# A change to a kernel

A Trainium2 kernel in raw Bass. Each change is traced through the code before it is run; then its result is given, and at the end why.

## The inputs

From the reference program:

~~~python
D_MODEL = 1024
BATCH = 1
SEQ = 512
DEPTH = 1
GRID_W = 64
N_HEADS = 8
HEAD_DIM = 64
ATTN_WIDTH = N_HEADS * HEAD_DIM
CONV_WIDTH = D_MODEL // 2
CONV_K = 3
WIN_ROWS_MAX = 8
WIN_COLS = 16
Q_COL_BLOCK = 16
KEY_COL_SPAN = 32
D_FF = 4 * D_MODEL
EPS = 1e-6
NEG_INF = -1e30
PROJ_SPLITS = [ATTN_WIDTH, ATTN_WIDTH, ATTN_WIDTH, CONV_WIDTH, CONV_WIDTH, CONV_WIDTH, D_MODEL]
PROJ_WIDTH = 3 * ATTN_WIDTH + 3 * CONV_WIDTH + 2 * D_MODEL
DEPTH_2 = 2
N_A_LAYERS = DEPTH_2 // 2
N_B_LAYERS = DEPTH_2 - N_A_LAYERS
D_FF_2 = 2816
RMS_EPS = 1e-6
RWKV_HEAD = 64
RWKV_HEADS = D_MODEL // RWKV_HEAD
DECAY_LORA = 64
AAA_LORA = 64
GATE_LORA = 128
GN_EPS = 64e-5
ATT_HEAD = 64
Q_HEADS = D_MODEL // ATT_HEAD
KV_HEADS = 4
GROUP = Q_HEADS // KV_HEADS
WINDOW = 128
BLOCK = 128
KV_WIDTH = KV_HEADS * ATT_HEAD
MASK_VALUE = -1e30
_drawn_inputs = setup_inputs
def setup_inputs(seed=0):
    out = dict(first_inputs(seed))
    for name, value in second_inputs(seed + 1).items():
        if name != "x":
            out[name + "_2"] = value
    return out
def setup_inputs(seed=0):
    import zlib
    import numpy as np
    out = dict(_drawn_inputs(seed))
    spreads = {}
    factors = {'q_norm_g': 8.0,
     'k_norm_g': 8.0,
     'rwkv_w1_2': 8.0,
     'rwkv_w2_2': 8.0,
     'rwkv_gn_b_2': 3.492,
     'attn_b_q_2': 8.0}
    for name, (base, spread) in spreads.items():
        noise = np.random.default_rng([zlib.crc32(name.encode()), seed]).standard_normal(out[name].shape)
        drawn = base * np.exp(spread * noise) if base else spread * noise
        out[name] = __import__('jax').numpy.asarray(drawn.astype(out[name].dtype))
    for name, factor in factors.items():
        out[name] = (out[name] * factor).astype(out[name].dtype)
    return out
~~~

## The kernel

This version passes the check below. Parts that the changes do not touch are left out, as marked.

~~~python
from contextlib import ExitStack
import numpy as np
from concourse import mybir
from concourse.alu_op_type import AluOpType as ALU
F32 = mybir.dt.float32
F32R = mybir.dt.float32r
ACT = mybir.ActivationFunctionType
AX_X = mybir.AxisListType.X
P = 128
T = 512
D = 1024
NT = D // P
SLAB = 2048
# ... lines 14 to 19 left out
FFN_CHUNKS = (8, 8, 6)
# ... lines 21 to 31 left out
FIRST = {}
_n = 0
for _name, _k in _PARTS:
    FIRST[_name] = _n
    _n += _k
SLABS = _n
VEC = {}
# ... lines 39 to 43 left out
    VEC[_name] = _v
    _v += _k
NVEC = _v
# ... lines 47 to 81 left out
    r, cc = np.divmod(np.arange(P), 16)
# ... lines 83 to 88 left out
        key = NA_KEY0[j] + kc
# ... lines 90 to 98 left out
def build(nc, x_in, stream, vec_in, cst_in, spread_in, restart_in, bias_in, mask_in, swa_in,
          x_out):
    ctx = ExitStack()
    with ctx:
# ... lines 103 to 106 left out
        w_raw = sb("w_raw", [P, 2, SLAB])
        w_hi = sb("w_hi", [P, 2, SLAB], F32R)
        w_lo = sb("w_lo", [P, 2, SLAB], F32R)
        x = sb("x_res", [P, NT, T])
        ybuf = sb("ybuf", [P, NT, T + 2])
        work = sb("work", [P, 24, T])
        scratch = sb("scratch", [P, 4, T])
        vecs = sb("vecs", [P, NVEC])
# ... lines 115 to 118 left out
        small = sb("small", [P, 32])
        area = sb("area", [P, 32, T])
        base = nc.sbuf_base - 32 * T * 4
        act_hi = nc.alloc_sbuf_tensor_at("act_hi", [P, NT, T], F32R, offset=base)
        act_lo = nc.alloc_sbuf_tensor_at("act_lo", [P, NT, T], F32R, offset=base + 8 * T * 4)
        hid_hi = nc.alloc_sbuf_tensor_at("hid_hi", [P, NT, T], F32R, offset=base + 16 * T * 4)
        hid_lo = nc.alloc_sbuf_tensor_at("hid_lo", [P, NT, T], F32R, offset=base + 24 * T * 4)
        ps = ctx.enter_context(nc.psum_tensor("ps", [P, 8, 512], F32))
        spill = nc.dram_tensor("spill", [8, P, NT, T], F32).ap()
        R_, K_, V_, LW_, A_, G_, Y_, BON_ = range(8)
        S = {n: sem(n) for n in (
# ... lines 130 to 136 stand in the diff
            "branch_made", "merged_made", "conv_done", "out_stored",
            "t_made", "mix_made", "mix_hi", "mix_lo", "lora_mm", "lora_lo", "lora_out", "spilled",
            "duo_loaded", "duo_vec", "kk_sq", "kk_sum", "kk_max", "kk_root", "kk_recip", "act_prep",
            "dve_prep", "job0_mm", "job1_mm", "job0_out", "job1_out",
# ... lines 141 to 147 stand in the diff
        def c(name, a=0, n=None, p0=0, p1=P):
            n = n if n is not None else {"ident": 128, "ones": 128, "blk64": 128, "blk1": 128, "sel": 16}.get(name, 64)
            return cst[p0:p1, CST[name] + a:CST[name] + a + n]
        def vec(name, k=0):
            return vecs[:, VEC[name] + k:VEC[name] + k + 1]
        def pairs(t):
            return t[:, :, 0:T].rearrange("p (a b) t -> p a b t", b=2)
        def banks(a, n=2):
            return ps[:, a:a + n, :]
# ... lines 157 to 161 left out
        def u_now(k):
            return ybuf[:, k, 1:T + 1]
# ... lines 164 to 168 left out
        NORMS = ["first", "mlp"]
# ... lines 170 to 177 left out
        NORM = {n: i for i, n in enumerate(NORMS)}
        PRE = [n for n in NORMS if not n.endswith("post")]
# ... lines 180 to 191 stand in the diff
        for f in range(4):
            for cn, n in enumerate(FFN_CHUNKS):
                PAIR_STEPS[f"ffn{f}_{cn}"] = _h
                _h += n // 2
        STEPS = (16, 32)
        IN_R, IN_K, IN_V, IN_LW, IN_A = (work[:, 2 * n:2 * n + 2, :] for n in range(5))
        TMP = {}
# ... lines 199 to 225 left out
        for j, (name, lhs, rhs, _) in enumerate(JOBS):
# ... lines 227 to 252 left out
        def _(sp):
# ... lines 254 to 260 left out
            with sp.Fori(1, SLABS // 2) as i:
                for s in range(2):
                    sp.wait_ge(S["lo_made"], i * 2 + (s - 1))
# ... lines 264 to 278 stand in the diff
            def slab_start(first, i, s):
# ... lines 280 to 303 stand in the diff
                    for k in range(4):
                        a = k * 512 + m * 128
                        wh, wl = w_hi[:, s, a:a + 128], w_lo[:, s, a:a + 128]
                        out = ps[:, 4 * s + m, :]
                        mm(out, wh, hi[:, k0 + k, :], start=(k == 0), stop=False)
# ... lines 309 to 336 stand in the diff
                    if t < steps:
                        g = g0 + t
# ... lines 339 to 383 left out
                pe.sem_inc(S["pe_waited"], 1)
            def chunk_of(tile):
                return lambda a, b, n: tile[a:b, 64 * n:64 * n + 64]
            def rwkv_duo(g):
# ... lines 388 to 410 left out
                for n in range(NCH):
# ... lines 412 to 442 left out
                    part(1, at, ch("XT"), lambda a, b, q: rhs_sb[a:b, 64 * q:64 * q + 64], True, True).then_inc(S["sa_mm"], 1)
                    pe.wait_ge(S["sa_out"], g * NCH + (n + 1))
                    waited()
# ... lines 446 to 453 stand in the diff
                mm(ps[0:16, 4, :], c("sel", 16 * j), scratch[:, j % 2, :], start=(j == 0), stop=(j == 7)).then_inc(S["qk_sum"], 1)
            pe.wait_ge(S["qk_recip"], 1)
            pe.wait_ge(S["spread_loaded"], 16)
            for j in range(8):
                if j >= 2:
                    pe.wait_ge(S["qk_done"], j - 1)
                mm(ps[:, 6 + j % 2, :], spread[0:16, 128 * j:128 * j + 128], rows16, start=True, stop=True).then_inc(S["qk_bcast"], 1)
            pe.wait_ge(S["qk_done"], 8)
            attention(0, na_q, na_k, None)
            for s in range(2):
                pe.wait_ge(S["branch_made"], 1)
# ... lines 465 to 478 stand in the diff
                pe.wait_ge(S["mix_lo"], NT * (j + 1))
                for k in range(NT):
                    a = k * 256 + col
                    wh, wl = w_hi[:, 0, a:a + 128], w_lo[:, 0, a:a + 128]
# ... lines 483 to 488 left out
            for j in range(24):
# ... lines 490 to 493 left out
                wh, wl = w_hi[:, 1, a:a + 128], w_lo[:, 1, a:a + 128]
# ... lines 495 to 519 left out
            mm(ps[0:16, 6, :], c("sel", 16 * 7), scratch[:, 1, :], start=False, stop=True).then_inc(S["gn_sum"], 1)
            pe.wait_ge(S["gn_recip"], 1)
            for m in range(NT):
                if m >= 2:
# ... lines 524 to 537 stand in the diff
                for a in range(2):
                    inst = nc.tensor.transpose(ps[:, 4 + b // 2, 256 * (b % 2) + 128 * a:256 * (b % 2) + 128 * a + 128],
                                               work[:, 22 + a, 128 * b:128 * b + 128], c("ident"))
            inst.then_inc(S["vtok_mm"], 1)
# ... lines 542 to 549 stand in the diff
            af = nc.scalar.activation
            def hi_next(first, i, s):
                act.wait_ge(raw_loaded[1 - s], (i + (first // 2 + s + 1 if s else first // 2 + 1)) * 16)
# ... lines 553 to 571 stand in the diff
                if end:
                    one(count // 2 - 1, 0)
                    one(count // 2 - 1, 1, more=False)
# ... lines 575 to 617 stand in the diff
                    if t < steps:
                        g = g0 + t
# ... lines 620 to 626 left out
                        for h in range(2):
                            inst = af(p_buf[:, t % 2, h, :], p_buf[:, t % 2, h, :], ACT.Exp,
                                      bias=small[:, 12 + 2 * (t % 2) + h:13 + 2 * (t % 2) + h],
# ... lines 630 to 653 left out
            def mix(j, wait):
                dst = hid_hi if j in (1, 4) else act_hi
                for k in range(NT + 1):
                    if k < NT:
# ... lines 658 to 660 left out
                        af(scratch[:, k % 2, :], u_now(k), ACT.Copy, scale=omu[:, NT * MIX[j] + k:NT * MIX[j] + k + 1]).then_inc(S["t_made"], 1)
                    if k == 0:
                        wait()
                    if k:
                        e = NT * j + k - 1
# ... lines 666 to 675 stand in the diff
                act.wait_ge(S["lora_mm"], 1)
                af(work[0:64, 0, :], ps[0:64, 0, :], ACT.Tanh)
                act.wait_ge(S["lora_mm"], 2)
                nc.scalar.copy(work[64:128, 1, :], ps[64:128, 1, :])
                act.wait_ge(S["slab_mm"], n0 + 1)
# ... lines 681 to 722 left out
                af(rows16b, rows16, ACT.Sqrt).then_inc(S["gn_root"], 1)
                for m in range(NT + 1):
                    if m < NT:
                        act.wait_ge(S["gn_scaled"], m + 1)
                        af(work[:, m, :], work[:, m, :], ACT.Identity, scale=vec("gn_g", m), bias=vec("gn_b", m)).then_inc(S["gn_affine"], 1)
# ... lines 728 to 736 stand in the diff
                    act.dma_start(tile, pairs(spill[row])[:, g]).then_inc(S["duo_loaded"], 16)
                act.wait_ge(S["duo_vec"], g + 1)
                act.wait_ge(S["duo_loaded"], g * 80 + 80)
                for q in range(2):
                    nc.scalar.activation(scratch[:, q, :], IN_K[:, q, :], ACT.Square, scale=duo_vec[:, q:q + 1]).then_inc(S["kk_sq"], 1)
# ... lines 742 to 762 left out
                act.dma_start(pairs(spill[Y_])[:, g], y_sb).then_inc(S["spilled"], 16)
                act.dma_start(pairs(spill[BON_])[:, g], bonus_sb).then_inc(S["spilled"], 16)
            act.wait_ge(S["consts_loaded"], 32)
# ... lines 766 to 787 stand in the diff
            act.wait_ge(S["conv_done"], 1)
            act.dma_start(spread[0:16, :], spread_in).then_inc(S["spread_loaded"], 16)
            attention(0, None)
            act.wait_ge(S["branch_made"], 1)
            def branch(i, s, dst):
                nc.scalar.copy(dst[:, 4 * s:4 * s + 4], ps[:, 4 * s:4 * s + 4, :]).then_inc(banks_free[s], 1)
# ... lines 794 to 839 stand in the diff
        def _(dve):
            tt = nc.vector.tensor_tensor
# ... lines 842 to 901 stand in the diff
                    else:
                        slabs(first, 4, add_to(ybuf))
                post(f"ffn{f}_post", 0.5)
            def attention(a, heads_bias):
                g0, steps = 16 * a, STEPS[a]
# ... lines 907 to 931 left out
            def rwkv_dve():
# ... lines 933 to 943 stand in the diff
                    if j == 3:
                        dve.wait_ge(banks_free[0], FIRST["lora"] // 2 + 1)
                        copy(hid_hi[:, 0:3, :], work[:, 0:3, :])
                        dve.drain()
# ... lines 948 to 995 left out
            def duo_dve(g):
# ... lines 997 to 1055 left out
                for n in range(NCH):
                    dve.wait_ge(S["rhs_mm"], g * NCH + (n + 1))
                    copy(rhs_sb, ps[:, 0, 0:128]).then_inc(S["rhs_out"], 1)
                    dve.wait_ge(S["st_mm"], g * NCH + (n + 1))
                    dve.wait_ge(S["st_out1"], g * (NCH + 1) + (n + 2))
# ... lines 1061 to 1068 stand in the diff
            dve.wait_ge(S["bias_loaded"], 32)
# ... lines 1070 to 1081 stand in the diff
                ts(area[:, 16 + j, :], z[:, 0:T], vec("conv_w", j), None, ALU.mult)
                dve.drain()
# ... lines 1084 to 1117 left out
            dve.drain()
            for j in range(4):
                o = work[:, j, :].rearrange("p (j r c) -> p r j c", j=4, r=8)
                inst = tt(hid_lo[:, j, :].rearrange("p (r j c) -> p r j c", j=4, r=8), o,
# ... lines 1122 to 1139 stand in the diff
            for k in range(NT):
                dve.wait_ge(S["merged_hi"], k + 1)
# ... lines 1142 to 1169 stand in the diff
                inst = tt(act_lo[:, k, :], work[:, k, :], act_hi[:, k, :].bitcast(F32), ALU.subtract)
# ... lines 1171 to 1178 left out
def stream_of(a):
    out = np.zeros((SLABS, P, SLAB), np.float32)
    def put(name, w, width=256, tiles=None):
        kt = w.shape[0] // P
# ... lines 1183 to 1191 left out
    for cn in range(4):
# ... lines 1193 to 1197 left out
        for cn, n in enumerate(FFN_CHUNKS):
# ... lines 1199 to 1232 left out
    bias = np.stack([rpb[:, rel_r, rel_c[:, n, :]] for n in range(3)], 2).transpose(1, 0, 2, 3)
# ... lines 1234 to 1248 left out
~~~

## The check

Each version is built for the chip and then run in the instruction-level simulator with its race detector on. The run must end, and the outputs must be finite and agree with the reference within bounds. A version can fail by a data race, a semaphore race, a deadlock, NaN or inf, wrong values, a read of memory that it has not written, or a refusal by the build. The simulator fills memory that was never written with NaN and refuses most reads of bytes that still belong to an earlier tile.

## Change 1, to the kernel above

~~~diff
--- before.py
+++ after.py
@@ -130,7 +130,7 @@
             "consts_loaded", "x_loaded", "bias_loaded", "raw0_loaded", "raw1_loaded", "hi_made", "lo_made", "slab_mm",
             "banks0_free", "banks1_free",
             "sq_made", "sum_mm", "mean_made", "root_made", "diag_made", "rstd_mm", "u_made", "uhi_made", "ulo_made",
-            "post_done",
+            "t_scaled", "x_made", "sig_made", "gdiag_made", "grstd_mm",
             "gate_made", "hid_made", "tile_made",
             "qk_sq", "qk_sum", "qk_mean", "qk_root", "qk_recip", "qk_bcast", "qk_done",
             "at_s", "at_vblk", "at_vt", "at_max", "at_exp", "at_vtok", "at_p", "at_pt", "at_ptsb", "at_o", "at_osb",
@@ -141,7 +141,7 @@
             "rhs_mm", "rhs_out", "sa_mm", "sa_out", "st_mm", "st_out", "st_out1", "y_mm", "y_out",
             "gn_loaded", "gn_mean", "gn_d", "gn_sq", "gn_sum", "gn_var", "gn_root", "gn_recip", "gn_bcast",
             "gn_scaled", "gn_affine", "gn_gated", "gn_hi", "gn_lo", "swa_loaded", "vtok_mm", "vtok_out",
-            "pe_waited", "spread_loaded", "dve_free", "gate_made2", "merged_hi",
+            "pe_waited", "spread_loaded", "dve_free", "merged_hi",
         )}
         raw_loaded = (S["raw0_loaded"], S["raw1_loaded"])
         banks_free = (S["banks0_free"], S["banks1_free"])
@@ -180,12 +180,16 @@
         PRE_NO = {n: i for i, n in enumerate(PRE)}
         SPLIT_NO = {n: i for i, n in enumerate(n for n in PRE if n != "mixer0_pre")}
         POST_NO = {n: i for i, n in enumerate([n for n in NORMS if n.endswith("post")])}
+        def squares(name):
+            return work[:, 0:8, :] if name == "first" else work[:, 12:20, :]
+        AFTER_POST = {"ffn0_post": "lora", "mixer0_post": "ffn1_in0", "ffn1_post": "kv", "ffn2_post": "q2",
+                      "mixer1_post": "ffn3_in0"}
         GAIN = {"first": "norm1_g", "mlp": "norm2_g", "kv": "kv_norm_g",
                 "ffn0_pre": "norm_g0", "ffn0_post": "norm_g1", "mixer0_pre": "norm_g2", "mixer0_post": "norm_g3",
                 "ffn1_pre": "norm_g4", "ffn1_post": "norm_g5", "ffn2_pre": "norm_g6", "ffn2_post": "norm_g7",
                 "mixer1_pre": "norm_g8", "mixer1_post": "norm_g9", "ffn3_pre": "norm_g10", "ffn3_post": "norm_g11"}
         PAIR_STEPS = {}
-        _h = 1
+        _h = 0
         for cn in range(4):
             PAIR_STEPS[f"mlp{cn}"] = _h
             _h += 4
@@ -264,15 +268,25 @@
                     sp.dma_start(w_raw[:, s, :], stream[i * 2 + s]).then_inc(raw_loaded[s], 16)
         @block.gpsimd
         def _(pool):
+            tt = nc.gpsimd.tensor_tensor
+            def lo(n, s):
+                pool.wait_ge(S["hi_made"], n + 1)
+                tt(w_lo[:, s, :], w_raw[:, s, :], w_hi[:, s, :].bitcast(F32), ALU.subtract).then_inc(S["lo_made"], 1)
             def split(first, end):
-                if end <= first:
-                    return
-                with pool.Fori(first // 2, end // 2) as i:
-                    for s in range(2):
-                        pool.wait_ge(S["hi_made"], i * 2 + (s + 1))
-                        nc.gpsimd.tensor_tensor(w_lo[:, s, :], w_raw[:, s, :], w_hi[:, s, :].bitcast(F32),
-                                                ALU.subtract).then_inc(S["lo_made"], 1)
-            split(0, SLABS)
+                with pool.Fori(0, (end - first) // 2) as i:
+                    lo(i * 2 + first, 1)
+                    lo(i * 2 + (first + 1), 0)
+            lo(0, 0)
+            done = 1
+            for name, n in POST_NO.items():
+                end = FIRST[AFTER_POST[name]] + 1 if name in AFTER_POST else SLABS - 1
+                split(done, end)
+                done = end
+                if name not in AFTER_POST:
+                    lo(end, 1)
+                for k in range(NT):
+                    pool.wait_ge(S["t_scaled"], NT * n + k + 1)
+                    tt(x[:, k, :], x[:, k, :], work[:, k, :], ALU.add).then_inc(S["x_made"], 1)
         @block.tensor
         def _(pe):
             mm = nc.tensor.matmul
@@ -280,24 +294,47 @@
                 pe.wait_ge(S["lo_made"], i * 2 + (first + s + 1))
                 if first or not isinstance(i, int):
                     pe.wait_ge(banks_free[s], i + first // 2)
-            def slab(first, i, s, hi, lo, k0=0, kt=8):
+            def slab(first, i, s, hi, lo, kt=8, middle=None):
                 slab_start(first, i, s)
                 for m in range(2):
                     for k in range(kt):
-                        a = k * 256 + m * 128
-                        wh, wl = w_hi[:, s, a:a + 128], w_lo[:, s, a:a + 128]
-                        out = ps[:, 2 * s + m, :]
-                        mm(out, wh, hi[:, k0 + k, :], start=(k == 0), stop=False)
-                        mm(out, wh, lo[:, k0 + k, :], start=False, stop=False)
-                        inst = mm(out, wl, hi[:, k0 + k, :], start=False, stop=(k == kt - 1))
+                        inst = product(s, m, k, hi, lo, k == kt - 1)
+                    if m == 0 and middle is not None:
+                        middle()
                 inst.then_inc(S["slab_mm"], 1)
-            def slabs(first, count, hi, lo, kt=8):
-                if first == 0:
-                    for s in range(2):
-                        slab(0, 0, s, hi, lo)
-                with pe.Fori(1 if first == 0 else 0, count // 2) as i:
+            def product(s, m, k, hi, lo, end):
+                a = k * 256 + m * 128
+                wh, wl = w_hi[:, s, a:a + 128], w_lo[:, s, a:a + 128]
+                out = ps[:, 2 * s + m, :]
+                mm(out, wh, hi[:, k, :], start=(k == 0), stop=False)
+                mm(out, wh, lo[:, k, :], start=False, stop=False)
+                return mm(out, wl, hi[:, k, :], start=False, stop=end)
+            def slabs(first, count, hi, lo, kt=8, begin=0):
+                with pe.Fori(begin, count // 2) as i:
                     for s in range(2):
                         slab(first, i, s, hi, lo, kt=kt)
+            def pre_slabs(name, first, count):
+                slab_start(first, 0, 0)
+                for k in range(NT):
+                    pe.wait_ge(S["ulo_made"], NT * SPLIT_NO[name] + k + 1)
+                    for m in range(2):
+                        inst = product(0, m, k, act_hi, act_lo, k == NT - 1)
+                inst.then_inc(S["slab_mm"], 1)
+                for n in range(4):
+                    sums(name, n)
+                slab(first, 0, 1, act_hi, act_lo, middle=lambda: spread_rms(name))
+                if count > 2:
+                    slabs(first, count, act_hi, act_lo, begin=1)
+            def post_slabs(name, first, hi, lo, kt=8):
+                for i in range(2):
+                    for s in range(2):
+                        if i and s:
+                            sums(name, 0)
+                            sums(name, 1)
+                        slab(first, i, s, hi, lo, kt=kt)
+                sums(name, 2)
+                sums(name, 3)
+                spread_rms(name)
             def wide_slab(first, s, hi, lo, k0):
                 slab_start(first, 0, s)
                 for m in range(4):
@@ -309,28 +346,29 @@
                         mm(out, wh, lo[:, k0 + k, :], start=False, stop=False)
                         inst = mm(out, wl, hi[:, k0 + k, :], start=False, stop=(k == 3))
                 inst.then_inc(S["slab_mm"], 1)
-            def norm(name):
+            def sums(name, n):
                 r = NORM[name]
-                for k in range(NT):
-                    pe.wait_ge(S["sq_made"], NT * r + k + 1)
+                pe.wait_ge(S["sq_made"], 4 * r + n + 1)
+                for k in (2 * n, 2 * n + 1):
                     for t in range(4):
-                        inst = mm(ps[:, 4, t:t + 1], scratch[:, k % 2, 128 * t:128 * t + 128], c("mean", n=1),
+                        inst = mm(ps[:, 4, t:t + 1], squares(name)[:, k, 128 * t:128 * t + 128], c("mean", n=1),
                                   start=(k == 0 and t == 0), stop=(k == NT - 1), skip_group_check=True)
-                    inst.then_inc(S["sum_mm"], 1)
-                pe.wait_ge(S["diag_made"], r + 1)
+                inst.then_inc(S["sum_mm"], 1)
+            def spread_rms(name):
+                pe.wait_ge(S["diag_made"], NORM[name] + 1)
                 mm(ps[:, 5, :], c("ones"), scratch[:, 2, :], start=True, stop=True).then_inc(S["rstd_mm"], 1)
-            def pre(name):
-                norm(name)
-                pe.wait_ge(S["ulo_made"], NT * (SPLIT_NO[name] + 1))
-            def hidden(key, first, n, kt):
-                slabs(first, n, act_hi, act_lo)
-                pe.wait_ge(S["hid_made"], PAIR_STEPS[key] + kt // 2)
-                slabs(first + n, 4, hid_hi, hid_lo, kt=kt)
             def ffn(f):
-                pre(f"ffn{f}_pre")
                 for cn, kt in enumerate(FFN_CHUNKS):
-                    hidden(f"ffn{f}_{cn}", FIRST[f"ffn{f}_in{cn}"], kt, kt)
-                norm(f"ffn{f}_post")
+                    key, first = f"ffn{f}_{cn}", FIRST[f"ffn{f}_in{cn}"]
+                    if cn == 0:
+                        pre_slabs(f"ffn{f}_pre", first, kt)
+                    else:
+                        slabs(first, kt, act_hi, act_lo)
+                    pe.wait_ge(S["hid_made"], PAIR_STEPS[key] + kt // 2)
+                    if cn < 2:
+                        slabs(first + kt, 4, hid_hi, hid_lo, kt=kt)
+                    else:
+                        post_slabs(f"ffn{f}_post", first + kt, hid_hi, hid_lo, kt=kt)
             def attention(a, q_of, k_of, v_of):
                 g0, steps = 16 * a, STEPS[a]
                 for t in range(steps + 2):
@@ -446,8 +484,7 @@
                     part(2, at, ch("bT"), lambda a, b, q: sa_sb[a:b, 64 * q:64 * q + 64], False, True).then_inc(S["st_mm"], 1)
                     part(3 + n % 2, at, lambda a, b, q: sa_sb[a:b, 64 * q:64 * q + 64], ch("RbT"), False, True).then_inc(S["y_mm"], 1)
             pe.wait_ge(S["consts_loaded"], 32)
-            pre("first")
-            slabs(0, 12, act_hi, act_lo)
+            pre_slabs("first", 0, 12)
             pe.wait_ge(S["conv_done"], 1)
             for j in range(8):
                 pe.wait_ge(S["qk_sq"], j + 1)
@@ -465,14 +502,26 @@
                 wide_slab(FIRST["attn_branch"], s, hid_hi, hid_lo, 0)
             for s in range(2):
                 wide_slab(FIRST["conv_branch"], s, hid_hi, hid_lo, 4)
-            slabs(FIRST["gates"], 8, act_hi, act_lo)
+            def spread_again():
+                pe.wait_ge(banks_free[1], FIRST["gates"] // 2)
+                pe.wait_ge(S["gdiag_made"], 1)
+                mm(ps[:, 5, :], c("ones"), scratch[:, 2, :], start=True, stop=True).then_inc(S["grstd_mm"], 1)
+            slab(FIRST["gates"], 0, 0, act_hi, act_lo, middle=spread_again)
+            slab(FIRST["gates"], 0, 1, act_hi, act_lo)
+            slabs(FIRST["gates"], 8, act_hi, act_lo, begin=1)
             pe.wait_ge(S["merged_made"], 1)
             slabs(FIRST["w_o"], 4, act_hi, act_lo)
-            pre("mlp")
             for cn in range(4):
-                hidden(f"mlp{cn}", FIRST[f"mlp_in{cn}"], 4, 8)
+                if cn == 0:
+                    pre_slabs("mlp", FIRST["mlp_in0"], 4)
+                else:
+                    slabs(FIRST[f"mlp_in{cn}"], 4, act_hi, act_lo)
+                pe.wait_ge(S["hid_made"], PAIR_STEPS[f"mlp{cn}"] + 4)
+                slabs(FIRST[f"mlp_out{cn}"], 4, hid_hi, hid_lo)
             ffn(0)
-            norm("mixer0_pre")
+            for n in range(4):
+                sums("mixer0_pre", n)
+            spread_rms("mixer0_pre")
             n = FIRST["lora"]
             pe.wait_ge(S["lo_made"], n + 1)
             for j, (col, hi, lo) in enumerate(((0, act_hi, act_lo), (0, hid_hi, hid_lo), (128, act_hi, act_lo))):
@@ -524,14 +573,11 @@
                     pe.wait_ge(S["gn_scaled"], m - 1)
                 mm(ps[:, 4 + m % 2, :], spread[0:16, 128 * m:128 * m + 128], rows16, start=True, stop=True).then_inc(S["gn_bcast"], 1)
             pe.wait_ge(S["gn_lo"], NT)
-            slabs(FIRST["rwkv_o"], 4, act_hi, act_lo)
-            norm("mixer0_post")
+            post_slabs("mixer0_post", FIRST["rwkv_o"], act_hi, act_lo)
             ffn(1)
-            pre("kv")
-            slabs(FIRST["kv"], 2, act_hi, act_lo)
+            pre_slabs("kv", FIRST["kv"], 2)
             ffn(2)
-            pre("mixer1_pre")
-            slabs(FIRST["q2"], 4, act_hi, act_lo)
+            pre_slabs("mixer1_pre", FIRST["q2"], 4)
             for s in range(2):
                 pe.wait_ge(banks_free[s], FIRST["o2"] // 2)
             for b in range(4):
@@ -542,8 +588,7 @@
             pe.wait_ge(S["vtok_out"], 1)
             attention(1, swa_q, swa_k, swa_v)
             pe.wait_ge(S["branch_made"], 2)
-            slabs(FIRST["o2"], 4, act_hi, act_lo)
-            norm("mixer1_post")
+            post_slabs("mixer1_post", FIRST["o2"], act_hi, act_lo)
             ffn(3)
         @block.scalar
         def _(act):
@@ -553,19 +598,21 @@
                 if first + s or not isinstance(i, int):
                     act.wait_ge(S["slab_mm"], i * 2 + (first + s))
                 nc.scalar.copy(w_hi[:, 1 - s, :], w_raw[:, 1 - s, :]).then_inc(S["hi_made"], 1)
-            def slabs(first, count, body=None):
-                def one(i, s, more=True):
+            def slabs(first, count, body=None, head=None):
+                def one(i, s, more=True, head=None):
                     if more:
                         hi_next(first, i, s)
+                    if head is not None:
+                        head()
                     if body is not None:
                         act.wait_ge(S["slab_mm"], i * 2 + (first + s + 1))
                         body(i, s)
-                begin = first == 0
+                begin = 1 if head is not None else 0
                 end = first + count == SLABS
                 if begin:
-                    one(0, 0)
+                    one(0, 0, head=head)
                     one(0, 1)
-                if count // 2 - end:
+                if count // 2 - end > begin:
                     with act.Fori(begin, count // 2 - end) as i:
                         one(i, 0)
                         one(i, 1)
@@ -575,43 +622,50 @@
             def evacuated(end):
                 for s in range(2):
                     act.wait_ge(banks_free[s], end // 2)
-            def norm(name, src):
-                r = NORM[name]
-                posts = sum(n.endswith("post") for n in NORMS[:r])
-                if src is x_of and posts:
-                    act.wait_ge(S["post_done"], posts)
+            def root(name):
+                act.wait_ge(S["mean_made"], NORM[name] + 1)
+                af(small[:, 4:8], small[:, 0:4], ACT.Sqrt).then_inc(S["root_made"], 1)
+            def norm_of_x(name):
+                for n in range(4):
+                    af(pairs(squares(name))[:, n], pairs(x)[:, n], ACT.Square).then_inc(S["sq_made"], 1)
+                root(name)
+            def pre(name, free, x_ready):
+                act.wait_ge(S["slab_mm"], free)
                 for k in range(NT):
-                    if k >= 2 or r:
-                        act.wait_ge(S["sum_mm"], NT * r + k - 1 if k >= 2 else NT * r)
-                    af(scratch[:, k % 2, :], src(k), ACT.Square).then_inc(S["sq_made"], 1)
-                act.wait_ge(S["mean_made"], r + 1)
-                af(small[:, 4:8], small[:, 0:4], ACT.Sqrt).then_inc(S["root_made"], 1)
-            def pre(name, src):
-                norm(name, src)
-                for k in range(NT):
-                    act.wait_ge(S["u_made"], NT * PRE_NO[name] + k + 1)
-                    nc.scalar.copy(act_hi[:, k, :], work[:, k, :]).then_inc(S["uhi_made"], 1)
-            def x_of(k):
-                return x[:, k, :]
-            def y_of(k):
-                return ybuf[:, k, 0:T]
-            def ffn(f):
-                pre(f"ffn{f}_pre", x_of)
+                    x_ready(k)
+                    af(act_hi[:, k, :], x[:, k, :], ACT.Copy, scale=vec(GAIN[name], k)).then_inc(S["uhi_made"], 1)
+            def x_after(name):
+                return lambda k: act.wait_ge(S["x_made"], NT * POST_NO[name] + k + 1)
+            def x_after_slabs(first):
+                return lambda k: act.wait_ge(banks_free[k // 2 % 2], first // 2 + k // 4 + 1)
+            def post_slabs(name, first):
+                def square(i, s):
+                    act.wait_ge(banks_free[s], i + (first // 2 + 1))
+                    af(pairs(squares(name))[:, i * 2 + s], pairs(ybuf)[:, i * 2 + s], ACT.Square).then_inc(S["sq_made"], 1)
+                slabs(first, 4, square)
+                root(name)
+            def ffn(f, free, x_ready):
+                pre(f"ffn{f}_pre", free, x_ready)
                 for cn, n in enumerate(FFN_CHUNKS):
-                    def gate(i, s):
-                        if s == 0:
-                            act.wait_ge(S["hid_made"], i + PAIR_STEPS[f"ffn{f}_{cn}"])
-                            af(work[:, 8, :], ps[:, 0, :], ACT.Silu)
-                            af(work[:, 9, :], ps[:, 1, :], ACT.Silu).then_inc(banks_free[0], 1)
                     first = FIRST[f"ffn{f}_in{cn}"]
-                    with act.Fori(0, n // 2) as i:
+                    def silu(i):
+                        act.wait_ge(banks_free[0], i + (first // 2 + 1))
+                        af(work[:, 8:10, :], work[:, 8:10, :], ACT.Silu).then_inc(S["gate_made"], 1)
+                    begin = 0
+                    if cn == 0:
+                        hi_next(first, 0, 0)
+                        norm_of_x(f"ffn{f}_pre")
+                        silu(0)
+                        hi_next(first, 0, 1)
+                        begin = 1
+                    with act.Fori(begin, n // 2) as i:
                         hi_next(first, i, 0)
-                        act.wait_ge(S["slab_mm"], i * 2 + (first + 1))
-                        gate(i, 0)
+                        silu(i)
                         hi_next(first, i, 1)
-                    slabs(first + n, 4)
-                evacuated(FIRST[f"ffn{f}_out2"] + 4)
-                norm(f"ffn{f}_post", y_of)
+                    if cn < 2:
+                        slabs(first + n, 4)
+                    else:
+                        post_slabs(f"ffn{f}_post", first + n)
             def attention(a, exp_out):
                 g0, steps = 16 * a, STEPS[a]
                 for t in range(steps + 2):
@@ -666,10 +720,11 @@
                         act.wait_ge(S["mix_made"], e + 1)
                         nc.scalar.copy(dst[:, k - 1, :], scratch[:, 2 + (k - 1) % 2, :]).then_inc(S["mix_hi"], 1)
             def rwkv_act():
-                norm("mixer0_pre", x_of)
+                act.wait_ge(S["x_made"], NT * (POST_NO["ffn0_post"] + 1))
+                norm_of_x("mixer0_pre")
                 n0 = FIRST["lora"]
                 hi_next(n0, 0, 0)
-                act.wait_ge(S["u_made"], NT * (PRE_NO["mixer0_pre"] + 1))
+                act.wait_ge(S["u_made"], NT)
                 mix(0, lambda: None)
                 mix(1, lambda: None)
                 mix(2, lambda: act.wait_ge(S["lora_mm"], 1))
@@ -728,9 +783,7 @@
                     if m:
                         act.wait_ge(S["gn_gated"], m)
                         nc.scalar.copy(act_hi[:, m - 1, :], work[:, m - 1, :]).then_inc(S["gn_hi"], 1)
-                slabs(FIRST["rwkv_o"], 4)
-                evacuated(FIRST["rwkv_o"] + 4)
-                norm("mixer0_post", y_of)
+                post_slabs("mixer0_post", FIRST["rwkv_o"])
             def duo_act(g):
                 act.wait_ge(S["dve_free"], g + 1)
                 for tile, row in ((IN_LW, LW_), (IN_A, A_), (IN_K, K_), (IN_R, R_), (IN_V, V_)):
@@ -766,22 +819,15 @@
             act.wait_ge(raw_loaded[0], 16)
             nc.scalar.copy(w_hi[:, 0, :], w_raw[:, 0, :]).then_inc(S["hi_made"], 1)
             act.wait_ge(S["x_loaded"], 16)
-            pre("first", x_of)
-            def qkv(i, s):
-                nc.scalar.copy(pairs(work)[:, i * 2 + s], banks(2 * s)).then_inc(banks_free[s], 1)
-            slabs(0, 6, qkv)
-            def cb(i, s):
-                nc.scalar.copy(pairs(ybuf)[:, i * 2 + s], banks(2 * s)).then_inc(banks_free[s], 1)
-            slabs(6, 2, cb)
-            def cc(i, s):
-                nc.scalar.copy(ybuf[:, 4 + 2 * s:6 + 2 * s, 1:T + 1], banks(2 * s)).then_inc(banks_free[s], 1)
-            slabs(8, 2, cc)
-            slabs(10, 2)
+            for k in range(NT):
+                af(act_hi[:, k, :], x[:, k, :], ACT.Copy, scale=vec(GAIN["first"], k)).then_inc(S["uhi_made"], 1)
+            slabs(0, 12, head=lambda: norm_of_x("first"))
+            evacuated(6)
             for j in range(8):
                 if j >= 2:
                     act.wait_ge(S["qk_sum"], j - 1)
                 else:
-                    act.wait_ge(S["rstd_mm"], 1)
+                    act.wait_ge(S["conv_done"], 1)
                 af(scratch[:, j % 2, :], work[:, j, :], ACT.Square).then_inc(S["qk_sq"], 1)
             act.wait_ge(S["qk_mean"], 1)
             af(rows16b, rows16, ACT.Sqrt).then_inc(S["qk_root"], 1)
@@ -794,46 +840,37 @@
             slabs(FIRST["attn_branch"], 2, lambda i, s: branch(i, s, ybuf[:, :, 0:T]))
             slabs(FIRST["conv_branch"], 2, lambda i, s: branch(i, s, work))
             def gates(i, s):
-                act.wait_ge(S["gate_made2"], i * 2 + (s + 1))
-                af(scratch[:, 0:2, :], banks(2 * s), ACT.Sigmoid).then_inc(banks_free[s], 1)
+                act.wait_ge(banks_free[s], i + (FIRST["gates"] // 2 + 1))
+                af(scratch[:, 0:2, :], scratch[:, 0:2, :], ACT.Sigmoid).then_inc(S["sig_made"], 1)
             slabs(FIRST["gates"], 8, gates)
             for k in range(NT):
                 act.wait_ge(S["tile_made"], k + 1)
                 nc.scalar.copy(act_hi[:, k, :], ybuf[:, k, 0:T]).then_inc(S["merged_hi"], 1)
             slabs(FIRST["w_o"], 4)
-            evacuated(FIRST["w_o"] + 4)
-            pre("mlp", x_of)
+            pre("mlp", FIRST["mlp_in0"], x_after_slabs(FIRST["w_o"]))
             for cn in range(4):
-                def relu(i, s):
-                    act.wait_ge(S["hid_made"], i * 2 + (PAIR_STEPS[f"mlp{cn}"] + s))
-                    af(work[:, 8:10, :], banks(2 * s), ACT.Relu).then_inc(S["gate_made"], 1)
-                slabs(FIRST[f"mlp_in{cn}"], 4, relu)
+                slabs(FIRST[f"mlp_in{cn}"], 4, head=(lambda: norm_of_x("mlp")) if cn == 0 else None)
                 slabs(FIRST[f"mlp_out{cn}"], 4)
-            evacuated(FIRST["mlp_out3"] + 4)
-            ffn(0)
+            ffn(0, FIRST["mlp_out3"], x_after_slabs(FIRST["mlp_out3"]))
             rwkv_act()
-            ffn(1)
-            pre("kv", x_of)
-            def kv(i, s):
-                for m in range(2):
-                    inst = af(work[:, 20 + 2 * s + m, :], ps[:, 2 * s + m, :], ACT.Identity, bias=vec("b_kv", 2 * s + m))
-                inst.then_inc(banks_free[s], 1)
-            slabs(FIRST["kv"], 2, kv)
-            ffn(2)
-            pre("mixer1_pre", x_of)
-            act.dma_start(scratch[:, 3, :].rearrange("p (b k) -> p b k", b=2), swa_in).then_inc(S["swa_loaded"], 16)
-            slabs(FIRST["q2"], 4)
+            ffn(1, FIRST["ffn1_in0"], x_after("mixer0_post"))
+            pre("kv", FIRST["kv"], x_after("ffn1_post"))
+            slabs(FIRST["kv"], 2, head=lambda: norm_of_x("kv"))
+            ffn(2, FIRST["ffn2_in0"], lambda k: None)
+            pre("mixer1_pre", FIRST["q2"], x_after("ffn2_post"))
+            def q2_head():
+                norm_of_x("mixer1_pre")
+                act.dma_start(work[:, 18, :].rearrange("p (b k) -> p b k", b=2), swa_in).then_inc(S["swa_loaded"], 16)
+            slabs(FIRST["q2"], 4, head=q2_head)
             act.wait_ge(S["vtok_mm"], 1)
             nc.scalar.copy(work[:, 16:18, :], ps[:, 4:6, :]).then_inc(S["vtok_out"], 1)
             attention(1, None)
             for k in range(NT):
                 act.wait_ge(S["at_osb"], STEPS[0] + STEPS[1])
                 nc.scalar.copy(act_hi[:, k, :], work[:, k, :]).then_inc(S["merged_hi"], 1)
-            slabs(FIRST["o2"], 4)
-            evacuated(FIRST["o2"] + 4)
-            norm("mixer1_post", y_of)
-            ffn(3)
-            act.wait_ge(S["post_done"], 6)
+            post_slabs("mixer1_post", FIRST["o2"])
+            ffn(3, FIRST["ffn3_in0"], x_after("mixer1_post"))
+            act.wait_ge(S["x_made"], NT * len(POST_NO))
             act.dma_start(x_out, x[:]).then_inc(S["out_stored"], 16)
             act.wait_ge(S["out_stored"], 16)
         @block.vector
@@ -842,60 +879,64 @@
             stt = nc.vector.scalar_tensor_tensor
             ts = nc.vector.tensor_scalar
             copy = nc.vector.tensor_copy
-            def norm(name):
+            def norm(name, factor=1.0):
                 r = NORM[name]
-                dve.wait_ge(S["sum_mm"], NT * (r + 1))
+                dve.wait_ge(S["sum_mm"], 4 * (r + 1))
                 ts(small[:, 0:4], ps[:, 4, 0:4], EPS, None, ALU.add).then_inc(S["mean_made"], 1)
                 dve.wait_ge(S["root_made"], r + 1)
                 nc.vector.reciprocal(small[:, 8:12], small[:, 4:8])
                 dve.drain()
+                diagonal(factor).then_inc(S["diag_made"], 1)
+                dve.wait_ge(S["rstd_mm"], r + 1)
+            def diagonal(factor):
                 for t in range(4):
-                    inst = ts(scratch[:, 2, 128 * t:128 * t + 128], c("ident"), small[:, 8 + t:9 + t], None, ALU.mult)
-                inst.then_inc(S["diag_made"], 1)
-                dve.wait_ge(S["rstd_mm"], r + 1)
-            def pre(name, src, dst=None, split=True):
+                    inst = ts(scratch[:, 2, 128 * t:128 * t + 128], c("ident"), small[:, 8 + t:9 + t], factor, ALU.mult, ALU.mult)
+                return inst
+            def pre(name):
+                for k in range(NT):
+                    dve.wait_ge(S["uhi_made"], NT * SPLIT_NO[name] + k + 1)
+                    stt(out=act_lo[:, k, :], in0=x[:, k, :], scalar=vec(GAIN[name], k), in1=act_hi[:, k, :].bitcast(F32),
+                        op0=ALU.mult, op1=ALU.subtract).then_inc(S["ulo_made"], 1)
                 norm(name)
-                for k in range(NT):
-                    stt(out=work[:, k, :] if dst is None else dst(k), in0=src(k), scalar=vec(GAIN[name], k), in1=ps[:, 5, :],
-                        op0=ALU.mult, op1=ALU.mult).then_inc(S["u_made"], 1)
-                if split:
-                    for k in range(NT):
-                        dve.wait_ge(S["uhi_made"], NT * SPLIT_NO[name] + k + 1)
-                        tt(act_lo[:, k, :], work[:, k, :], act_hi[:, k, :].bitcast(F32), ALU.subtract).then_inc(S["ulo_made"], 1)
+                keep_rms()
+            def keep_rms():
+                copy(scratch[:, 3, :], ps[:, 5, :])
+                dve.drain()
             def post(name, factor):
-                norm(name)
+                norm(name, factor)
                 for k in range(NT):
                     stt(out=work[:, k, :], in0=ybuf[:, k, 0:T], scalar=vec(GAIN[name], k), in1=ps[:, 5, :],
-                        op0=ALU.mult, op1=ALU.mult)
-                dve.drain()
-                for k in range(NT):
-                    inst = stt(out=x[:, k, :], in0=work[:, k, :], scalar=factor, in1=x[:, k, :], op0=ALU.mult, op1=ALU.add)
-                inst.then_inc(S["post_done"], 1)
-            def x_of(k):
-                return x[:, k, :]
+                        op0=ALU.mult, op1=ALU.mult).then_inc(S["t_scaled"], 1)
+            rms2 = scratch[:, 3, :].unsqueeze(1).broadcast_to([P, 2, T])
             def slabs(first, count, body):
                 with dve.Fori(0, count // 2) as i:
                     for s in range(2):
                         dve.wait_ge(S["slab_mm"], i * 2 + (first + s + 1))
                         body(i, s)
-            def hidden_pair(dst, s):
-                tt(work[:, 10:12, :], banks(2 * s), work[:, 8:10, :], ALU.mult)
-                tt(pairs(hid_hi)[:, dst], banks(2 * s), work[:, 8:10, :], ALU.mult).then_inc(banks_free[s], 1)
-                dve.drain()
-                tt(pairs(hid_lo)[:, dst], work[:, 10:12, :], pairs(hid_hi)[:, dst].bitcast(F32), ALU.subtract).then_inc(S["hid_made"], 1)
+            def scaled(dst, s):
+                return tt(dst, banks(2 * s), rms2, ALU.mult)
             def add_to(acc):
                 def body(i, s):
                     a = pairs(acc)[:, i * 2 + s]
                     tt(a, banks(2 * s), a, ALU.add).then_inc(banks_free[s], 1)
                 return body
             def ffn(f):
-                pre(f"ffn{f}_pre", x_of)
+                pre(f"ffn{f}_pre")
                 for cn, n in enumerate(FFN_CHUNKS):
                     first = FIRST[f"ffn{f}_in{cn}"]
+                    g0 = 11 * f + sum(FFN_CHUNKS[:cn]) // 2
                     with dve.Fori(0, n // 2) as i:
+                        dve.drain()
+                        dve.wait_ge(S["slab_mm"], i * 2 + (first + 1))
+                        scaled(work[:, 8:10, :], 0).then_inc(banks_free[0], 1)
                         dve.wait_ge(S["slab_mm"], i * 2 + (first + 2))
-                        dve.wait_ge(banks_free[0], i + (first // 2 + 1))
-                        hidden_pair(i, 1)
+                        scaled(work[:, 10:12, :], 1).then_inc(banks_free[1], 1)
+                        dve.drain()
+                        dve.wait_ge(S["gate_made"], i + (g0 + 1))
+                        tt(pairs(hid_hi)[:, i], work[:, 10:12, :], work[:, 8:10, :], ALU.mult)
+                        tt(work[:, 10:12, :], work[:, 10:12, :], work[:, 8:10, :], ALU.mult)
+                        dve.drain()
+                        tt(pairs(hid_lo)[:, i], work[:, 10:12, :], pairs(hid_hi)[:, i].bitcast(F32), ALU.subtract).then_inc(S["hid_made"], 1)
                     first += n
                     if cn == 0:
                         slabs(first, 4, lambda i, s: copy(pairs(ybuf)[:, i * 2 + s], banks(2 * s)).then_inc(banks_free[s], 1))
@@ -933,11 +974,13 @@
                 dve.drain()
                 ts(omu[:], vecs[:, VEC["mu0"]:VEC["mu0"] + 48], -1.0, 1.0, ALU.mult, ALU.add)
                 ts(oma[:], vecs[:, VEC["k_a"]:VEC["k_a"] + 8], -1.0, 1.0, ALU.mult, ALU.add)
+                norm("mixer0_pre")
                 nc.vector.memset(ybuf[:, :, 0:1], 0.0)
                 nc.vector.memset(work[64:128, 0, :], 0.0)
                 nc.vector.memset(work[0:64, 1, :], 0.0)
-                dve.drain()
-                pre("mixer0_pre", x_of, dst=u_now, split=False)
+                for k in range(NT):
+                    stt(out=u_now(k), in0=x[:, k, :], scalar=vec(GAIN["mixer0_pre"], k), in1=ps[:, 5, :],
+                        op0=ALU.mult, op1=ALU.mult).then_inc(S["u_made"], 1)
                 dve.drain()
                 for j in range(6):
                     hi, lo = (hid_hi, hid_lo) if j in (1, 4) else (act_hi, act_lo)
@@ -1061,8 +1104,6 @@
                     ts(state[:, (n + 1) % 2, 0:64], ps[:, 2, 0:64], grown[0][:, n, 64:65], None, ALU.mult).then_inc(S["st_out"], 1)
                 dve.wait_ge(S["y_mm"], (g + 1) * NCH)
                 nc.vector.memset(small[:, 30:31], 0.0).then_inc(S["dve_free"], 1)
-            dve.sem_inc(S["hid_made"], 1)
-            dve.sem_inc(S["gate_made2"], 1)
             for q in range(2):
                 nc.vector.memset(ybuf[:, 4:8, q * (T + 1):q * (T + 1) + 1], 0.0)
             dve.wait_ge(S["consts_loaded"], 32)
@@ -1070,12 +1111,25 @@
             ts(gains8[:, 0:1], vec("q_norm_g"), 0.125, None, ALU.mult)
             na_bias = work[:, 12:24, :].rearrange("p k t -> p (k t)").rearrange("p (h k) -> p h k", h=8)
             na_mask = area[:, 24:26, :].rearrange("p k t -> p (k t)")[:, 0:768]
-            pre("first", x_of)
+            pre("first")
+            with dve.Fori(0, 3) as i:
+                for s in range(2):
+                    dve.wait_ge(S["slab_mm"], i * 2 + (s + 1))
+                    scaled(pairs(work)[:, i * 2 + s], s).then_inc(banks_free[s], 1)
+            for s in range(2):
+                dve.wait_ge(S["slab_mm"], 7 + s)
+                scaled(pairs(ybuf)[:, s], s).then_inc(banks_free[s], 1)
+            for s in range(2):
+                dve.wait_ge(S["slab_mm"], 9 + s)
+                scaled(ybuf[:, 4 + 2 * s:6 + 2 * s, 1:T + 1], s).then_inc(banks_free[s], 1)
             tt(na_bias, na_bias, na_mask.unsqueeze(1).broadcast_to([P, 8, 768]), ALU.add)
             for s in range(2):
                 dve.wait_ge(S["slab_mm"], 11 + s)
                 z = ybuf[:, 4 + 2 * s:6 + 2 * s, 1:T + 1]
-                tt(z, banks(2 * s), z, ALU.mult).then_inc(banks_free[s], 1)
+                scaled(scratch[:, 0:2, :], s).then_inc(banks_free[s], 1)
+                dve.drain()
+                tt(z, scratch[:, 0:2, :], z, ALU.mult)
+                dve.drain()
             dve.drain()
             for j in range(4):
                 z = ybuf[:, 4 + j, :]
@@ -1122,18 +1176,18 @@
                           hid_hi[:, j, :].rearrange("p (r j c) -> p r j c", j=4, r=8).bitcast(F32), ALU.subtract)
             inst.then_inc(S["branch_made"], 1)
             n0 = FIRST["gates"]
-            def gated(acc):
-                def body(i, s, off):
-                    dve.wait_ge(banks_free[s], i + (n0 // 2 + 1 + off))
-                    a = pairs(acc)[:, i * 2 + s]
-                    return tt(a, scratch[:, 0:2, :], a, ALU.mult)
-                return body
-            with dve.Fori(0, 2) as i:
-                for s in range(2):
-                    gated(ybuf)(i, s, 0).then_inc(S["gate_made2"], 1)
-            with dve.Fori(0, 2) as i:
-                for s in range(2):
-                    gated(work)(i, s, 2).then_inc(S["gate_made2"], 1)
+            diagonal(1.0).then_inc(S["gdiag_made"], 1)
+            dve.wait_ge(S["grstd_mm"], 1)
+            keep_rms()
+            for n, acc in enumerate((ybuf, work)):
+                with dve.Fori(0, 2) as i:
+                    for s in range(2):
+                        dve.drain()
+                        dve.wait_ge(S["slab_mm"], i * 2 + (n0 + 4 * n + s + 1))
+                        scaled(scratch[:, 0:2, :], s).then_inc(banks_free[s], 1)
+                        dve.wait_ge(S["sig_made"], i * 2 + (4 * n + s + 1))
+                        a = pairs(acc)[:, i * 2 + s]
+                        tt(a, scratch[:, 0:2, :], a, ALU.mult)
             dve.drain()
             for k in range(NT):
                 tt(ybuf[:, k, 0:T], ybuf[:, k, 0:T], work[:, k, :], ALU.add).then_inc(S["tile_made"], 1)
@@ -1142,28 +1196,42 @@
                 inst = tt(act_lo[:, k, :], ybuf[:, k, 0:T], act_hi[:, k, :].bitcast(F32), ALU.subtract)
             inst.then_inc(S["merged_made"], 1)
             slabs(FIRST["w_o"], 4, add_to(x))
-            pre("mlp", x_of)
+            pre("mlp")
             for cn in range(4):
                 def relu2(i, s):
-                    dve.wait_ge(S["gate_made"], i * 2 + (PAIR_STEPS[f"mlp{cn}"] + s))
-                    hidden_pair(i * 2 + s, s)
+                    scaled(work[:, 8:10, :], s).then_inc(banks_free[s], 1)
+                    dve.drain()
+                    for out in (pairs(hid_hi)[:, i * 2 + s], work[:, 10:12, :]):
+                        stt(out=out, in0=work[:, 8:10, :], scalar=0.0, in1=work[:, 8:10, :], op0=ALU.max, op1=ALU.mult)
+                    dve.drain()
+                    tt(pairs(hid_lo)[:, i * 2 + s], work[:, 10:12, :], pairs(hid_hi)[:, i * 2 + s].bitcast(F32),
+                       ALU.subtract).then_inc(S["hid_made"], 1)
+                    dve.drain()
                 slabs(FIRST[f"mlp_in{cn}"], 4, relu2)
                 slabs(FIRST[f"mlp_out{cn}"], 4, add_to(x))
             ffn(0)
             rwkv_dve()
             ffn(1)
-            pre("kv", x_of)
+            pre("kv")
+            def biased(dst, b, s):
+                scaled(dst, s)
+                dve.drain()
+                return tt(dst, dst, b.unsqueeze(2).broadcast_to([P, 2, T]), ALU.add)
+            for s in range(2):
+                dve.wait_ge(S["slab_mm"], FIRST["kv"] + s + 1)
+                at = VEC["b_kv"] + 2 * s
+                biased(work[:, 20 + 2 * s:22 + 2 * s, :], vecs[:, at:at + 2], s).then_inc(banks_free[s], 1)
             ffn(2)
-            pre("mixer1_pre", x_of)
+            pre("mixer1_pre")
             with dve.Fori(0, 2) as i:
                 for s in range(2):
                     dve.wait_ge(S["slab_mm"], i * 2 + (FIRST["q2"] + s + 1))
-                    b = vecs[:, VEC["b_q"]:VEC["b_q"] + 8].rearrange("p (a b) -> p a b", b=2)[:, i * 2 + s]
-                    tt(pairs(work)[:, i * 2 + s], banks(2 * s), b.unsqueeze(2).broadcast_to([P, 2, T]), ALU.add)
+                    q = pairs(work)[:, i * 2 + s]
+                    biased(q, vecs[:, VEC["b_q"]:VEC["b_q"] + 8].rearrange("p (a b) -> p a b", b=2)[:, i * 2 + s], s)
                     dve.drain()
-                    ts(pairs(work)[:, i * 2 + s], pairs(work)[:, i * 2 + s], 0.125, None, ALU.mult).then_inc(banks_free[s], 1)
+                    ts(q, q, 0.125, None, ALU.mult).then_inc(banks_free[s], 1)
             dve.wait_ge(S["swa_loaded"], 16)
-            swa_mask = scratch[:, 3, :].rearrange("p (b k) -> p b k", b=2)
+            swa_mask = work[:, 18, :].rearrange("p (b k) -> p b k", b=2)
             attention(1, lambda t: swa_mask[:, min(t % 4, 1), :].unsqueeze(1).broadcast_to([P, 2, 256]))
             for k in range(NT):
                 dve.wait_ge(S["merged_hi"], NT + k + 1)
~~~

### Trace

Step 1, the hunks in order.
- Semaphores: `post_done` and `gate_made2` go; `t_scaled`, `x_made`, `sig_made`, `gdiag_made`, `grstd_mm` come.
- `squares` puts squares in work 0:8 ("first") or 12:20. `AFTER_POST` is new, and `_h` starts at 0.
- Pool: `lo_made` goes out in odd/even pairs, and Pool does x += work, with `x_made`.
- PE: `slab` gains `middle`. `pre_slabs` and `post_slabs` interleave slabs in banks 0-3 with sums in bank 4 and the spread in bank 5. `spread_again` serves gates.
- ACT: act_hi = x·gain, squares in pairs, silu/sigmoid in place, `head`, and the swa mask in work 18.
- DVE: act_lo by stt, RMS kept in scratch 3, `scaled` evacuation, a diagonal carrying the factor, and relu2, biased and conv rewritten.

Step 2, Pool order. `lo(0, 0)` makes slab 0. `split(1, end)` makes slab 1 in slot 1, slab 2 in slot 0, and so on. The first end is FIRST["lora"]+1, so lora's first slab is the last one before Pool waits on `t_scaled`. Does ACT make that hi without needing x? `post_slabs` runs `slabs(first, 4, square)`; its trip (1,1) calls `hi_next`, which makes slab first+4 before the square. ACT only then waits for `x_made` 8 in `rwkv_act`. The other names follow their posts the same way: ffn1_in0, kv, q2, ffn3_in0. At the end, `split(done, SLABS - 1)` covers an even count and `lo(end, 1)` is the odd last slab. ACT makes that slab in `one(1,0)`, and `more=False` stops there. Is w_lo overwritten while PE reads it? `lo(n)` needs `hi_made` n+1, which ACT gives after `slab_mm` n-1, that is, once slab n-2 is finished. No cycle and no overwrite.

Step 3, `pre_slabs("first", 0, 12)`. ACT writes act_hi with `uhi_made` 1..8, and DVE writes act_lo with `ulo_made` 1..8. PE runs slab 0 in banks 0 and 1, one accumulation group per bank, so k outside m clears nothing of the other. ACT's `one(0,0)` makes hi of slab 1, then the squares, `sq_made` 1..4. PE sums give `sum_mm` 4, DVE `mean_made`, ACT `root_made`, DVE `diag_made` 1. PE reaches `spread_rms` after m=0 of slab 1, whose lo is already made. `rstd_mm` 1 releases `keep_rms`, then DVE evacuates slab 0. The loop from i=1 waits `banks_free[s]` >= 1. Every wait has an earlier producer.

Step 4, bank 4. Only k=0, t=0 has start. By the Trainium skill's PSUM page that clears the bank's bits, so columns 1..3 first overwrite and later add. Slabs between sums touch banks 0-3 only, so `post_slabs` may split the group. DVE reads column 0:4 after all four `sum_mm`. Bank 5 is rewritten only after the next `diag_made`, which follows DVE's last read of it.

Step 5, data of "first". DVE writes work 0:12 after the squares were summed; the bias lies in 12:24, disjoint. Slabs 7,8 by count go to ybuf 0:4, 9,10 to ybuf 4:8, and 11,12 through scratch 0:2 with a drain before the product. ACT's qk squares use scratch 0,1; is that a clash? `act.wait_ge(S["conv_done"], 1)` sits before j=0 and 1. `evacuated(6)` asks 3 on each side, which covers q and k.

Step 6, gates. Scratch 3 is rebuilt from small 8:12. Did attention keep those columns? Its visible column use starts at 12 (`12 + 2 * (t % 2) + h`); the DVE attention lines are left out, so this stays an open residue. PE waits for `banks_free[1]` at gates//2, so ACT has emptied bank 5 of the conv branch, then `gdiag_made`. DVE issued that diagonal straight after `branch_made`, so no cycle. First trip: `slab_mm` n0+1, scaled, `banks_free`, ACT sigmoid, `sig_made` 1, product, drain. The last trip (n=1, i=1, s=1) waits n0+8 and `sig_made` 8; ACT gives 8. Work written by the conv branch is complete, because the gate slabs waited on `banks_free`.

Step 7, mlp. `x_after_slabs(w_o)`: k=0 waits side 0 at +1, k=2 side 1 at +1, k=6 side 1 at +2, matching pair i*2+s. PE waits `hid_made` 0+4, 4+4, and so on; relu2 gives four per chunk. max(v,0)·v is relu squared, and drains stand between each write and read of 8:12. For act_hi, ffn0's `pre` needs only `slab_mm` FIRST["mlp_out3"]: mlp_out reads hid, so act_hi is free.

Step 8, ffn. `gate_made` for f=0 runs 1..4, 5..8, 9..11, with g0 0, 4, 8; f=1 starts at 11. In the first chunk (`cn == 0`) ACT peels trip 0, then loops from 1. Trip 0: DVE scales bank pair 0, ACT silu, DVE multiplies. The next trip's write of 8:10 follows the awaited silu. For DVE's hid writes, the preceding out slabs were awaited by `slab_mm`.

Step 9, `post_slabs`. PE issues slabs 0,1,2, then needs `sq_made` 4r+1 and +2. Those need the evacuation of slabs 0 and 1, and hi of slab 3 is made in ACT's (1,0), which needs `slab_mm` first+2. No cycle. Squares in 12:20 do not meet work 0:8 or 8:12. For mixer0_post the gn operands were consumed before the last `gn_gated`, which ACT awaited.

Step 10, Pool and x. Pool reads work[:, k] after `t_scaled`. Next writers: the rwkv memset of work 0 now follows `norm("mixer0_pre")`, which needs ACT's squares, which need `x_made` 8; closed. q2's writes to work 0:8 follow `x_after("ffn2_post")` through `uhi_made`. x's earlier readers all precede the post. The final wait is 8·6=48, from six posts. Pool works on fp32 SBUF, legal there.

Step 11, the mask. The DMA into work 18 is issued after `norm_of_x`, whose `root` waits `mean_made`, hence after PE summed square tile 6. DVE waits `swa_loaded`. K and V sit in 20:24 and vtok in 16:18. Whether hidden attention buffers include 18 is not printed, but in attention(0) the bias filled 12:24, so shared buffers are elsewhere.

Step 12, arithmetic and operands. Biases of kv and q2 come after scaling, with drains. The factor 0.5 enters the diagonal only, and small 8:12 stays plain. `scaled` has one PSUM and one SBUF input. ffn2 reuses x with `lambda k: None`; x is unchanged since ffn1_post. `u_made` is now used only by mixer0_pre, and the wait is 8.

Step 13, weighing. No fault was followed to its end. The riskiest new access is Pool's in-place x update beside the reuse of work 0:8, closed by `act.wait_ge(S["x_made"], ...)` ahead of every later norm. What remains is small 8:12 and work 18 inside unseen attention lines, which would give wrong values. The forecast is a pass.

Verdict before the run: it passes the check (chance of passing: 80 in 100).

### Result

The version passed the check.

## Why change 1 passed

A near version failed with a data race:

~~~text
RaceCondition: Single-core race (core 0)
WRITE(work) without proper synchronization with prior op READ(work) which is Pool instruction #101, but this WRITE is only synchronized with Pool instructions through #99.
Prior Instruction I-110 :  PL TensorTensor wait:S[t_scaled]>=1 out=[dt.float32@x_res_set:[[4096, 128], [1, 512]]] in=[dt.float32@x_res_set:[[4096, 128], [1, 512]], dt.float32@work_set:[[12288, 128], [1, 512]]] op=AluOpType.add  update:S[x_made]++1
Current Instruction I-13193 : DVE Memset out=[dt.float32@work_set+786432:[[12288, 64], [1, 512]]] mode=Const constant=0 
~~~

From that version to this one:

~~~diff
--- before.py
+++ after.py
@@ -975,9 +975,8 @@
                 ts(omu[:], vecs[:, VEC["mu0"]:VEC["mu0"] + 48], -1.0, 1.0, ALU.mult, ALU.add)
                 ts(oma[:], vecs[:, VEC["k_a"]:VEC["k_a"] + 8], -1.0, 1.0, ALU.mult, ALU.add)
+                norm("mixer0_pre")
                 nc.vector.memset(ybuf[:, :, 0:1], 0.0)
                 nc.vector.memset(work[64:128, 0, :], 0.0)
                 nc.vector.memset(work[0:64, 1, :], 0.0)
-                dve.drain()
-                norm("mixer0_pre")
                 for k in range(NT):
                     stt(out=u_now(k), in0=x[:, k, :], scalar=vec(GAIN["mixer0_pre"], k), in1=ps[:, 5, :],
~~~

At `ffn0_post`, DVE writes `work[:, k, :]` and increments `t_scaled`. Pool then reads that tile in `tt(x[:, k, :], x[:, k, :], work[:, k, :], ALU.add)`. Soon after, DVE clears `work[64:128, 0, :]` and `work[0:64, 1, :]` in `rwkv_dve`.

The line that keeps this right is `norm("mixer0_pre")` standing above the memsets. It waits on `sum_mm`. PE gives that only after `sq_made`, and ACT gives `sq_made` only after `act.wait_ge(S["x_made"], NT * (POST_NO["ffn0_post"] + 1))`, which is 8. So all eight Pool adds are complete before DVE goes on.

The near version had the memsets and `dve.drain()` first and the norm after. The message pairs I-110, Pool's add waiting for `t_scaled` 1 (tile 0), with I-13193, a DVE memset at offset 786432 = 64 × 12288, which is `work[64:128, 0, :]`. The memset was synchronized with Pool only through #99, and the read was #101. The drain there waited for DVE alone. The second memset, on tile 1, likely races too (not run).

The rule, from the message and the code: a write on one engine needs a semaphore chain from another engine's earlier read of those bytes.

On a chip. No chip run of this version is shown, and a pass in the simulator leaves that open.

The trace in hindsight. The forecast was right. Step 10 decided it: it names the rwkv memset of work 0 and closes it through `norm("mixer0_pre")`, the squares and `x_made` 8, the chain whose absence made the near version fail. One sentence of step 4 is too broad: bank 5 is not rewritten only after the next `diag_made`. `wide_slab` with s=1 writes `ps[:, 4 * s + m, :]`, which includes bank 5 (step 6 itself speaks of bank 5 of the conv branch), and the `gn_bcast` products and the vtok transposes write it too. Among the printed norm spreads the sentence holds, and the forecast did not depend on the rest. Recounted: six posts of eight tiles give 48; `gate_made` runs 4 + 4 + 3 = 11 per ffn; work 18 is square tile 6 of 12:20.

Step 6 left small 8:12 open, and step 11 partly guessed about work 18; both rest on attention lines left out. The pass settles both doubts for the simulator, with its inputs and bounds.

To carry over. When an add moves from DVE to Pool, find the next DVE write to each tile that Pool reads, and follow a semaphore chain from Pool's increment to it; a `dve.drain()` does not cover Pool's read.
